# A change to a kernel

A Trainium2 kernel in Tile. Each change is traced through the code before it is run; then its result is given, and at the end why.

## The inputs

From the reference program:

~~~python
D_MODEL = 1024
BATCH = 1
SEQ = 2048
DEPTH = 1
GRID_W = 64
NA_W = D_MODEL // 2
NA_HEAD_DIM = 64
NA_HEADS = NA_W // NA_HEAD_DIM
NA_KH = 8
NA_KW = 16
ML_W = D_MODEL // 2
ML_HEADS = 4
ML_HEAD_DIM = ML_W // ML_HEADS
MIX_W = NA_W + ML_W
ML_CHUNK = 64
CONV_W = 5
EPS = 1e-6
IN_SPLITS = (NA_W,) * 4 + (ML_W,) * 5 + (ML_HEADS,) * 4
IN_W = 4 * NA_W + 5 * ML_W + 4 * ML_HEADS
HEAD_DIM = 64
MIX_WIDTH = D_MODEL
FOURIER_WIDTH = MIX_WIDTH // 2
ATTN_WIDTH = MIX_WIDTH - FOURIER_WIDTH
N_FOURIER_GROUPS = FOURIER_WIDTH // HEAD_DIM
N_SLOTS = ATTN_WIDTH // HEAD_DIM
DILATED_CONFIGS = ((128, 1), (512, 4), (2048, 16))
N_CFG = len(DILATED_CONFIGS)
N_ATTN_HEADS = N_SLOTS * N_CFG
QKV_WIDTH = N_ATTN_HEADS * HEAD_DIM
IN_WIDTH = 2 * FOURIER_WIDTH + 3 * QKV_WIDTH + ATTN_WIDTH
SPLIT_POINTS = tuple(int(p) for p in np.cumsum([FOURIER_WIDTH, FOURIER_WIDTH, QKV_WIDTH, QKV_WIDTH, QKV_WIDTH]))
NORM_EPS = 1e-6
MASK_VALUE = -1e30
_drawn_inputs = setup_inputs
def setup_inputs(seed=0):
    out = dict(first_inputs(seed))
    for name, value in second_inputs(seed + 1).items():
        if name != "x":
            out[name + "_2"] = value
    return out
def setup_inputs(seed=0):
    import zlib
    import numpy as np
    out = dict(_drawn_inputs(seed))
    spreads = {}
    factors = {'b_ada': 3.652,
     'norm_w': 2.731,
     'conv_b': 8.0,
     'rpb': 8.0,
     'ml_norm_w': 3.635,
     'norm_w_2': 6.355,
     'q_norm_w_2': 8.0,
     'k_norm_w_2': 8.0}
    for name, (base, spread) in spreads.items():
        noise = np.random.default_rng([zlib.crc32(name.encode()), seed]).standard_normal(out[name].shape)
        drawn = base * np.exp(spread * noise) if base else spread * noise
        out[name] = __import__('jax').numpy.asarray(drawn.astype(out[name].dtype))
    for name, factor in factors.items():
        out[name] = (out[name] * factor).astype(out[name].dtype)
    return out
~~~

## The kernel

This version passes the check below. Parts that the changes do not touch are left out, as marked.

~~~python
from contextlib import ExitStack
import numpy as np
import concourse.bass as bass
import concourse.tile as tile
from concourse import bass_isa, mybir
from concourse._compat import with_exitstack
F32 = mybir.dt.float32
F16 = mybir.dt.float16
BF = mybir.dt.bfloat16
I32 = mybir.dt.int32
AF = mybir.ActivationFunctionType
OP = mybir.AluOpType
AX = mybir.AxisListType
PSUM = bass.MemoryType.PSUM
T = 2048
D = 1024
NT = T // 128
KT = D // 128
EPS = 1e-6
# ... lines 20 to 24 left out
def merge(*streams):
    streams = [list(x) for x in streams if x]
    total = [sum(c for c, _ in x) or 1.0 for x in streams]
    done = [0.0] * len(streams)
    pos = [0] * len(streams)
    out = []
    while True:
        best = None
        for i, x in enumerate(streams):
            if pos[i] < len(x):
                f = (done[i] + 0.5 * x[pos[i]][0]) / total[i]
                if best is None or f < best[0]:
                    best = (f, i)
        if best is None:
            return out
        i = best[1]
        out.append(streams[i][pos[i]])
        done[i] += streams[i][pos[i]][0]
        pos[i] += 1
# ... lines 44 to 51 left out
class Arena:
# ... lines 53 to 55 left out
    def take(self, want, top=False):
        n = -(-want // 32) * 32
        fit = [i for i, (o, m) in enumerate(self.free) if m >= n]
        if not fit:
            raise MemoryError(f"{n} words, free {self.free}")
        i = fit[-1 if top else 0]
        o, m = self.free[i]
        if m == n:
            self.free.pop(i)
        else:
            self.free[i] = (o, m - n) if top else (o + n, m - n)
        return Buf(self, o + m - n if top else o, n, want)
# ... lines 68 to 81 left out
    def done(self):
        self.a.give(self.o, self.n)
class Ring:
    def __init__(self, arena, n, words):
        self.all = arena.take(n * words)
        o = self.all.o
        self.b = [Buf(arena, o + i * words, words) for i in range(n)]
        self.i = -1
    def next(self):
        self.i += 1
        return self.b[self.i % len(self.b)]
    def done(self):
        self.all.done()
@with_exitstack
def tile_kernel(ctx: ExitStack, tc: tile.TileContext, A, out):
    nc = tc.nc
    pe, act, dve, pool, sp = nc.tensor, nc.scalar, nc.vector, nc.gpsimd, nc.sync
    big = ctx.enter_context(tc.tile_pool(name="big", bufs=1))
    sm = ctx.enter_context(tc.tile_pool(name="sm", bufs=4))
    dram = ctx.enter_context(tc.tile_pool(name="dram", bufs=1, space=bass.MemoryType.DRAM))
# ... lines 102 to 108 stand in the diff
        if name in DBG:
            return DBG[name]
        return dram.tile(shape, dt, name=name)
    vh_d = dbuf("vh_d", [T, 1024], F16)
    o_na = dbuf("o_na", [T, 512])
    y_d = dbuf("y_d", [T, D])
# ... lines 115 to 117 left out
    ub_d = dbuf("ub_d", [8, T])
    gate_d = dbuf("gate_d", [1, D])
    x2_d = dbuf("x2_d", [T, D])
# ... lines 121 to 132 stand in the diff
        return st().bitcast(BF)
    def mm(o, l, r, first, last, **k):
        LAST[0] = pe.matmul(o, lhsT=l, rhs=r, start=first, stop=last, **k)
    def mark(s):
        MARKS.append((s, LAST[0].ins.name))
    def stt(o, a, s, b, op0, op1, e=None):
        (e or dve).scalar_tensor_tensor(o, a, s, b, op0=op0, op1=op1)
    def tt(o, a, b, op, e=None):
        (e or dve).tensor_tensor(out=o, in0=a, in1=b, op=op)
    def ts(o, a, s1, s2, op0, op1=None, e=None):
        if op1 is None:
            (e or dve).tensor_scalar(o, a, s1, None, op0=op0)
        else:
            (e or dve).tensor_scalar(o, a, s1, s2, op0=op0, op1=op1)
    def bcast(ap, n=128):
        return bass.AP(tensor=ap.tensor, offset=ap.offset, ap=[[0, n]] + [list(p) for p in ap.ap])
    def small(tag, n, bufs=2, dt=F32):
        return sm.tile([128, n], dt, tag=tag, name=tag, bufs=bufs)
    def tiles(ap):
        return ap.rearrange("(t p) c -> p t c", p=128)
    def const(name, shape, src):
        t = big.tile(shape, src.dtype, name=name)
        sp.dma_start(out=t, in_=src)
# ... lines 156 to 177 stand in the diff
        ts(m, am, lo, 1e30, OP.max, OP.min)
        ts(p.bitcast(I32), m.bitcast(I32), 0x7F800000, None, OP.bitwise_and)
        ts(s_out.bitcast(I32), p.bitcast(I32), -1, (254 + up) << 23, OP.mult, OP.add)
        ts(u_out, p, 2.0 ** -up, None, OP.mult)
    class WUnit:
        def __init__(self, src, cols, uh, mult=None, rows=None):
            self.src, self.cols, self.uh, self.mult, self.rows = src, cols, uh, mult, rows
            self.n = sum(n for _, n in cols)
        def load(self):
            self.raw = ar.take(KT * self.n, True)
            self.rv = self.raw.t[:, :KT * self.n].rearrange("p (k n) -> p k n", n=self.n)
            v = self.src.rearrange("(k p) c -> p k c", p=128)
            o = 0
            for c0, n in self.cols:
                sp.dma_start(out=self.rv[:, :, o:o + n], in_=v[:, :, c0:c0 + n])
                o += n
        def prep(self):
            step = min(KT, max(1, 1024 // self.n))
            ch = [(k, min(KT, k + step)) for k in range(0, KT, step)]
            L = []
            def begin():
                self.am = small("am", 8)
            L.append(begin)
            for i, (a, b) in enumerate(ch):
# ... lines 202 to 208 stand in the diff
                    else:
                        dve.tensor_reduce(out=self.am[:, a:b], in_=v, axis=AX.X, op=OP.max,
                                          apply_absolute_value=True)
                L.append(f)
            def scale():
                m, r = small("wm", 1), small("wr", 1)
                n = len(ch)
                if self.rows is not None:
                    n = KT
                    tt(self.am, self.am, self.rows[1], OP.mult)
                dve.tensor_reduce(out=m, in_=self.am[:, :n], axis=AX.X, op=OP.max)
                pool.partition_all_reduce(r, m, 128, bass_isa.ReduceOp.max)
                self.s, self.u, self.c = small("ws", 1, 4), small("wu", 1, 4), small("wc", 1, 8)
                if self.rows is None:
                    self.mx = small("wx", 1, 4)
                    dve.tensor_copy(out=self.mx, in_=r)
                pow2(r, self.s, self.u, 14)
                if self.uh is None:
                    dve.tensor_copy(out=self.c, in_=self.u)
                elif isinstance(self.uh, float):
# ... lines 229 to 253 left out
        def stream(self):
            return [(0.01, self.load), (8.0, lambda: None)] + self.prep()
        def now(self):
            self.load()
            run(self.prep())
        def done(self):
            self.pair.done()
    def run(L):
        for _, f in L:
            f()
    def mm_list(kind, a, w, c0, c1):
# ... lines 265 to 270 left out
        for k in range(KT):
            wh, wl = w.hi[:, k, c0:c1], w.lo[:, k, c0:c1]
            hh, hl = HP[:, 0, k, sl], HP[:, 1, k, sl]
# ... lines 274 to 278 left out
    def group(kind, a, w, evac, c0=0, c1=None, parts=3):
        box = {}
        L = []
        per = 24 // parts
        n = 512 if kind == "ch" else (c1 or w.n) - c0
        for q in range(parts):
            def f(q=q):
                if q == 0:
                    box["p"] = pj()
                o = box["p"][:, :n]
                ops = mm_list(kind, a, w, c0, c1 or w.n)
                for i in range(per * q, per * q + per):
                    mm(o, ops[i][0], ops[i][1], i == 0, i == 23)
                if q == parts - 1:
                    evac(a, box["p"][:, :n])
            L.append((per * (n / 2.4 + 2.5), f))
        return L
    def tok_groups(w, evac, c0=0, c1=None, ts_=range(NT)):
# ... lines 297 to 301 left out
        sp.dma_start_transpose(out=dst, in_=src)
    def put_h(t, hh):
        turn(HP.rearrange("p s k n -> p (s k) n")[:, :, 128 * t:128 * t + 128], hh.rearrange("p s c -> p (s c)"))
# ... lines 305 to 310 left out
        sp.dma_start(out=xt[t], in_=A["x"][t * 128:(t + 1) * 128, :])
# ... lines 312 to 315 left out
    sp.dma_start(out=badb.t[:, :2048], in_=bcast(A["b_ada"][0:2048]))
    sp.dma_start(out=nwb.t[:, :1024], in_=bcast(A["norm_w"]))
    uh1 = big.tile([128, 1], F32, name="uh1")
    W = {}
# ... lines 320 to 339 left out
        act.activation(sq_dump(), xt[t], AF.Square, accum_out=ssq[:, t:t + 1])
        rsqrt(rx[:, t:t + 1], ssq[:, t:t + 1], 1.0 / D, EPS)
    def rows_build(t):
# ... lines 343 to 345 left out
        hh = hhr.next().h.rearrange("p (s c) -> p s c", s=2)
# ... lines 347 to 351 left out
    csil = big.tile([128, 8], F32, name="csil")
    ce = small("ce", 8, 1)
    act.activation(ce, ccol, AF.Exp, scale=-1.0)
# ... lines 355 to 362 left out
        sp.dma_start(out=ad[:, :2048], in_=A["w_ada"][k * 128:(k + 1) * 128, 0:2048])
# ... lines 364 to 381 left out
    act.activation(arow, arow, AF.Copy, scale=s1_)
    act.activation(brow_, brow_, AF.Copy, scale=s1_)
# ... lines 384 to 386 left out
    hhr = Ring(ar, 2, 1024)
# ... lines 388 to 391 left out
        sp.dma_start(out=r, in_=bcast(b_in[col:col + 256]))
        return r
    def v_evac(w, row, dst, c0):
        def f(t, p):
            s = st()[:, :w.n]
            stt(s, p, w.c, row, OP.mult, OP.add)
            sp.dma_start(out=dst[t * 128:(t + 1) * 128, c0:c0 + w.n], in_=s)
        return f
    LN = 14 * float(np.log(2.0))
    class Na:
# ... lines 402 to 425 left out
        def project(self, g):
            L = []
            for i in range(2):
                def evac(g, p, i=i):
                    s = st()
                    act.activation(s, p, AF.Identity, scale=self.c[:, i:i + 1], bias=self.b[:, i:i + 1])
                    d = (self.q, self.k)[i].h.rearrange("p (s t) -> p s t", s=2)
                    sl = slice(512 * g, 512 * g + 512)
                    dve.tensor_copy(out=d[:, 0, sl], in_=s)
                    tt(d[:, 1, sl], s, d[:, 0, sl], OP.subtract)
                L += group("ch", g, W["qk", self.p], evac, 128 * i, 128 * i + 128)
            return L
        def load(self):
# ... lines 439 to 460 left out
        def steps(self):
            S = {}
# ... lines 463 to 469 left out
            def a(i):
                R0, n, inner, c = geo(i)
                sp_ = [p2(), p2()]
                for x, y in ((0, 0), (0, 1), (1, 0)):
                    for n0, n1 in ((0, 512), (512, n)):
                        if n1 <= n0:
                            continue
                        for h in range(2):
                            hs = slice(64 * h, 64 * h + 64)
                            mm(sp_[h][:, n0:n1], q[hs, x, 128 * i:128 * i + 128],
                               kk[hs, y, 64 * R0 + n0:64 * R0 + n1], x + y == 0, x == 1)
                for h in range(2):
                    sc, nm, sm_ = scr.next().t, small("nm", 2, 6), small("sme", 1, 8)
                    b = self.bt[h].t
                    bb = b[:, 1024:1600] if inner else b[:, 64 * c:64 * c + 512]
                    dve.tensor_tensor_reduce(out=sc[:, :n], in0=sp_[h][:, :n], in1=bb, op0=OP.add, op1=OP.min,
                                             accum_out=nm[:, 0:1], scale=self.nu, scalar=3e38)
# ... lines 487 to 493 stand in the diff
                    S[i, h] = (PT, sm_)
            def c(h):
                def f(i):
                    R0, n, inner, cc = geo(i)
                    PT, sm_ = S.pop((i, h))
                    o = pt()
                    nt = -(-n // 128)
                    for t in range(nt):
                        kp = min(128, n - 128 * t)
                        for x, y in ((0, 0), (0, 1), (1, 0)):
                            mm(o[:, 0:64], PT[0:kp, 5 * x + t, :], self.V4[0:kp, R0 // 2 + t, h, y],
                               t + x + y == 0, t == nt - 1 and x == 1)
                    rs = small("rs", 1, 4)
                    dve.reciprocal(rs, sm_)
                    if h == 0:
                        S["o", i] = wk.tile([128, 134], F32, tag="o2", name="os", bufs=4)
                    os_ = S["o", i]
                    ts(os_[:, 64 * h:64 * h + 64], o[:, 0:64], rs, nvu, OP.mult, OP.mult)
                    if h == 1:
                        sp.dma_start(out=o_na[128 * i:128 * i + 128, 128 * self.p:128 * self.p + 128],
                                     in_=os_[:, 0:128])
                return f
            return pipeline(list(range(NT)), [(0, 1450, a), (1, 440, c(0)), (1, 440, c(1))])
        def done(self):
            for s in [self.q, self.k, self.v] + self.bt:
                s.done()
# ... lines 520 to 522 left out
    sp.dma_start(out=rv, in_=bcast(b_in[1024:1536]))
# ... lines 524 to 534 left out
        sp.dma_start(out=vh_d[t * 128:(t + 1) * 128, :].rearrange("p (h s d) -> p h s d", h=8, s=2), in_=o)
# ... lines 536 to 541 left out
    for t in range(NT):
        def nxt(t=t):
# ... lines 544 to 560 left out
    scr, phr, ptr = Ring(ar, 4, 576), Ring(ar, 3, 640), Ring(ar, 4, 640)
# ... lines 562 to 564 left out
    def gate_groups():
# ... lines 566 to 569 left out
        def evac(t, p):
            stt(G[:, 16 * t:16 * t + 16], p, W["g"].c, grow, OP.mult, OP.add)
        L = [(1.0, pre)]
        for t in range(NT):
            L += group("tok", t, W["g"], evac, parts=1)
        return L
    def mv_groups(i):
        box = {}
        def evac(t, p):
            if "r" not in box:
                box["r"] = v_evac(W["mv", i], brow(3072 + 256 * i), v_ml, 256 * i)
            box["r"](t, p)
        return tok_groups(W["mv", i], evac) + [(1.0, W["mv", i].done)]
    for p in range(4):
        if p < 3:
            fill = [(1.0, na[p + 1].pre)]
            for g in range(4):
                fill += na[p + 1].project(g)
            fill += [(1.0, W["qk", p + 1].done)]
            if p < 2:
                nx = W["qk", p + 2].stream()
            else:
                nx = W["mv", 0].stream()
# ... lines 593 to 599 stand in the diff
            W["qk", 0].done()
        na[p].done()
    mark("ml0")
    for b_ in (scr, phr, ptr):
        b_.done()
    scr, ptr = Ring(ar, 4, 516), Ring(ar, 2, 512)
    gsl = ar.take(1200)
    ubr, cnb = Ring(ar, 2, 512), ar.take(516)
    G = gsl.t[:, 0:288]
    COL = gsl.t[:, 288:800].rearrange("p (q n h d) -> p q n h d", q=4, n=NT, h=4)
# ... lines 610 to 612 left out
    class Ml:
        def __init__(self, h):
            self.h = h
        def project(self):
            w, h = W["mq", self.h], self.h
            L = []
            def pre():
                self.qk = [ar.take(2064), ar.take(2064)]
                for s in self.qk:
# ... lines 622 to 630 left out
            for i in range(2):
                def evac(g, p, i=i):
                    act.activation(self.qk[i].t[:, 2 + 512 * g:514 + 512 * g], p, AF.Identity, scale=w.c,
                                   bias=bmqk[:, 4 * i + h:4 * i + h + 1])
# ... lines 635 to 651 left out
        def tr(self):
# ... lines 653 to 659 left out
            def f(g):
                p = pt()
                for j in range(4):
                    c0 = 128 * (4 * g + j)
                    pe.transpose(p[:, 128 * j:128 * j + 128], self.qk[1].t[:, c0:c0 + 128], ident)
                act.activation(self.kt.t[:, 512 * g:512 * g + 512], p, AF.Copy, scale=128.0 ** -0.5)
# ... lines 666 to 668 left out
        def steps(self):
# ... lines 670 to 672 left out
            S = {}
# ... lines 674 to 679 left out
            def a(n):
# ... lines 681 to 687 left out
                for d in range(2):
                    c0 = 128 * ch[d]
# ... lines 690 to 707 left out
            def b(n):
# ... lines 709 to 711 left out
                X = buf[:, 256:514].rearrange("p (d e) -> p d e", d=2)
                cur = box.get("cn")
                new = cnb.t[:, 258 * (n % 2):258 * (n % 2) + 258].rearrange("p (d e) -> p d e", d=2)
                for d in range(2):
                    c0 = 128 * ch[d]
# ... lines 717 to 873 left out
    def gate_tanh(key, col0, dst, full):
        def one(i):
            box = {}
            w = W[key, i]
            def evac(t, p):
                if "r" not in box:
                    box["r"] = brow(col0 + 256 * i)
                z = st()
                stt(z[:, 0:256], p, w.c, box["r"], OP.mult, OP.add)
                act.activation(z[:, 256:512], z[:, 0:256], AF.Tanh, scale=0.5)
                o = z[:, 256:512]
                if full:
                    stt(z[:, 0:256], o, 1.0, z[:, 0:256], OP.add, OP.mult)
                    o = z[:, 0:256]
                sp.dma_start(out=dst[128 * t:128 * t + 128, 256 * i:256 * i + 256], in_=o)
            return tok_groups(w, evac) + [(1.0, w.done)]
        return one
    def na_gate(i):
        box = {}
        w = W["nz", i]
        def evac(t, p):
            if t == 0:
                box["r"] = brow(1536 + 256 * i)
            sl = slice(128 * t, 128 * t + 128)
            z, o = st(), rows2.next().t
            sp.dma_start(out=o, in_=o_na[sl, 256 * i:256 * i + 256])
            stt(z[:, 0:256], p, w.c, box["r"], OP.mult, OP.add)
            act.activation(z[:, 256:512], z[:, 0:256], AF.Tanh, scale=0.5)
            stt(z[:, 0:256], z[:, 256:512], 1.0, z[:, 0:256], OP.add, OP.mult)
            stt(o, z[:, 0:256], 0.5, o, OP.mult, OP.mult)
            sp.dma_start(out=y_d[sl, 256 * i:256 * i + 256], in_=o)
        return tok_groups(w, evac) + [(1.0, w.done)]
# ... lines 906 to 908 left out
    run(gate_groups() + [(1.0, W["g"].done)])
    run(merge(ml[0].project(), gate_rows(), W["o", 0].stream()))
    mark("ml")
    run(merge(og(0), ml[0].tr(), W["o", 1].stream()))
    plan = [
        merge(og(1), W["mq", 1].stream()) + merge(ml[1].project(), W["z", 0].stream()),
# ... lines 915 to 921 stand in the diff
        others = [plan[h]]
        if h:
            run(ml[h].tr())
            others.append(ml[h - 1].post())
        run(merge(ml[h].steps(), *others))
# ... lines 927 to 953 stand in the diff
    stt(nw2a, nw2, -1.0, nw2, OP.mult, OP.max)
    def unit2(cols):
        return WUnit(w2, cols, UH2, rows=(nw2, nw2a))
    class Mix:
# ... lines 958 to 963 stand in the diff
            pow2(am, s, u, 14)
            yy = self.yy.next().h.rearrange("p (s c) -> p s c", s=2)
            act.activation(yy[:, 0], y, AF.Copy, scale=s)
# ... lines 967 to 984 stand in the diff
    fnb = ar.take(1024)
    fnr = fnb.t
    sp.dma_start(out=fnr, in_=bcast(A["final_norm_w"]))
    mark("p10")
    xr, yr = Ring(ar, 5, 1024), Ring(ar, 2, 1024)
    yyr, ytr, hhr = Ring(ar, 1, 1024), Ring(ar, 2, 1024), Ring(ar, 1, 1024)
    mix = Mix(wo, yyr, ytr)
    X = {}
    def res(ap, e):
        return ap[128 * e:128 * e + 128]
    def o_loady(t):
        y = yr.next().t[:, :1024]
        sp.dma_start(out=y, in_=res(y_d, t))
        X[t] = y
    def o_split(t):
        mix.split(t, X.pop(t))
# ... lines 1001 to 1023 stand in the diff
        sp.dma_start(out=res(u_d, t), in_=s)
    def u_group(t):
# ... lines 1026 to 1040 stand in the diff
        o = 512 * c + 128 * p
        uw.append(unit2([(1024 + o, 128), (2560 + o, 128), (4096 + o, 128)]))
    uw[0].load()
    KS, VS = 2.0 ** 11, 2.0 ** -20
    C1, C2, C3 = (float(np.cos(2 * np.pi * j / 16)) for j in (1, 2, 3))
    ftb = ar.take(2944)
    sp.dma_start(out=ftb.t, in_=A["ftab"])
# ... lines 1048 to 1051 left out
    ABs = ar.take(1024)
# ... lines 1053 to 1055 left out
    ab = ar.take(512)
    cs_t = ab.t[:, 0:256]
    sp.dma_start(out=cs_t, in_=A["dft64"])
    wf = ab.t[:, 256:512].rearrange("p (t d) -> p t d", d=64)
    sp.dma_start(out=wf, in_=A["w_fourier_2"].rearrange("(t p) d -> p t d", p=128))
    for ct in range(4):
        p = pt()
        mm(p[:, 0:64], cs_t[:, 0:128], wf[:, ct], True, True)
        mm(p[:, 64:128], cs_t[:, 128:256], wf[:, ct], True, True)
        for g in range(2):
            gs_ = slice(64 * g, 64 * g + 64)
            dve.tensor_copy(out=AA[gs_, ct, 64 * g:64 * g + 64], in_=p[gs_, 0:64])
            ts(BB[gs_, ct, 64 * g:64 * g + 64], p[gs_, 64:128], -1.0, None, OP.mult)
    ab.done()
# ... lines 1070 to 1075 stand in the diff
        def __init__(self, ct):
            self.ct = ct
        def steps(self):
            ct = self.ct
            Ls = []
            B = {}
            def blk(x, j0, j1=None):
                return x[:, 128 * j0:128 * (j0 + 1 if j1 is None else j1)]
            def load():
                self.U = ar.take(2048)
                B["U"] = self.U.t
                sp.dma_start(out=self.U.t.rearrange("p (t c) -> p t c", t=NT),
                             in_=tiles(u_d)[:, :, 128 * ct:128 * ct + 128])
            Ls.append((1, load))
            def s1():
                self.G = ar.take(2048)
                B["G"] = self.G.t
                U, G_ = B["U"], B["G"]
                tt(blk(G_, 0, 8), blk(U, 0, 8), blk(U, 8, 16), OP.add)
                tt(blk(U, 8, 16), blk(U, 0, 8), blk(U, 8, 16), OP.subtract)
            Ls.append((1000, s1))
            def s2():
                U, G_ = B["U"], B["G"]
                tt(blk(U, 0, 4), blk(G_, 0, 4), blk(G_, 4, 8), OP.add)
                tt(blk(U, 4, 8), blk(G_, 0, 4), blk(G_, 4, 8), OP.subtract)
                tt(blk(G_, 12, 14), blk(U, 0, 2), blk(U, 2, 4), OP.add)
                tt(blk(G_, 4), blk(U, 0), blk(U, 2), OP.subtract)
                tt(blk(G_, 0), blk(G_, 12), blk(G_, 13), OP.add)
                tt(blk(G_, 8), blk(G_, 12), blk(G_, 13), OP.subtract)
                tt(blk(G_, 12), blk(U, 1), blk(U, 3), OP.subtract)
                tt(blk(U, 0), blk(U, 5), blk(U, 7), OP.subtract)
                tt(blk(U, 1), blk(U, 5), blk(U, 7), OP.add)
                stt(blk(G_, 2), blk(U, 0), C2, blk(U, 4), OP.mult, OP.add)
                stt(blk(G_, 6), blk(U, 0), -C2, blk(U, 4), OP.mult, OP.add)
                stt(blk(G_, 10), blk(U, 1), C2, blk(U, 6), OP.mult, OP.add)
                stt(blk(G_, 14), blk(U, 1), C2, blk(U, 6), OP.mult, OP.subtract)
            Ls.append((2000, s2))
            def s3():
# ... lines 1114 to 1120 stand in the diff
                stt(e, p2_, C2, b0, OP.mult, OP.add)
                stt(f, p2_, -C2, b0, OP.mult, OP.add)
                ts(g, p3_, C3, None, OP.mult)
                stt(g, p1_, C1, g, OP.mult, OP.add)
                ts(h, p3_, -C1, None, OP.mult)
                stt(h, p1_, C3, h, OP.mult, OP.add)
                tt(blk(G_, 1), e, g, OP.add)
                tt(blk(G_, 7), e, g, OP.subtract)
                tt(blk(G_, 3), f, h, OP.add)
                tt(blk(G_, 5), f, h, OP.subtract)
            Ls.append((2000, s3))
            def s3b():
                U, G_ = B["U"], B["G"]
                q1, q2, q3 = (blk(U, j) for j in range(3, 6))
                b4 = blk(U, 12)
                e, f, g, h = (blk(U, j) for j in (9, 10, 11, 13))
                stt(e, q2, C2, b4, OP.mult, OP.add)
                stt(f, q2, C2, b4, OP.mult, OP.subtract)
# ... lines 1139 to 1148 left out
            def s4(k1):
                G_ = B["G"]
# ... lines 1151 to 1178 left out
            def s5(g):
                p = pt()
                for i in range(4):
                    c0 = 512 * g + 128 * i
# ... lines 1183 to 1195 left out
    class Dil:
# ... lines 1197 to 1202 left out
        def project(self):
            w = uw[self.i]
            Ls = []
            S = {}
            r, nb, L = self.r, self.nb, self.L
            nk = 128 if nb == 1 else 512
            def pre():
# ... lines 1210 to 1228 left out
                ts(s_, s_, KS, None, OP.mult)
                ts(self.b[:, :nk], self.b[:, :nk], s_, None, OP.mult)
                self.un = small("qbu", 2, 3)
                for h in range(2):
                    ts(self.un[:, h:h + 1], u_, -sg[h] / KS, None, OP.mult)
                self.vu = small("vu", 1, 3)
                ts(self.vu, w.c, 1.0 / VS, None, OP.mult)
                S["qr"] = qr
            Ls.append((1.0, pre))
            def evac(n, t, p):
                j = n % 4
                if j == 0:
                    S["qk"] = qk4r.next().t[:, :1024].rearrange("p (j c) -> p j c", j=4)
                    S["ss"] = small("ss16", 16)
                act.activation(S["qk"][:, j], p[:, 0:256], AF.Copy, scale=w.c)
                sq = st()[:, 0:256]
                act.activation(sq, p[:, 0:256], AF.Square, scale=w.c)
                v = p[:, 256:384].rearrange("p (h d) -> p h d", h=2)
                hi, lo = self.V4[:, n, :, 0], self.V4[:, n, :, 1]
                act.activation(hi, v, AF.Copy, scale=VS)
                stt(lo, v, VS, hi, OP.mult, OP.subtract)
# ... lines 1250 to 1272 stand in the diff
                e, n0 = divmod(512 * c, L)
                q0 = e * self.Lq + self.Lq - L + n0
                for h in range(2):
                    if r == 16:
                        d = self.Q[:, h, 512 * c:512 * c + 512]
                    else:
                        d = self.Q[:, h, q0:q0 + 512]
                    turn(d.rearrange("p (j n) -> p j n", j=4), o[:, 512 * h:512 * h + 512])
                turn(self.K[:, 4 * c:4 * c + 4].rearrange("p t x n -> p (t x) n"), o[:, 1024:2560])
                if nb > 1 and n0 + 512 == L:
                    q0 = e * self.Lq
# ... lines 1284 to 1290 stand in the diff
            r, L, nb = self.r, self.L, self.nb
            nw = 1 if nb == 1 else 2
            W_ = 128 * nw
            items = [(e, i) for e in range(r) for i in range(nb)]
            S = {}
            bs = self.b[:, :(128 if nb == 1 else 512)]
            def key_tiles(e, i):
                if nb == 1:
                    return [e]
                return [e * nb, e * nb + nb - 1] if i == 0 else [e * nb + i - 1, e * nb + i]
            def span(it, x, hs=slice(0, 128)):
                a = key_tiles(*it)
                if len(a) == 1:
                    return self.K[hs, a[0], x, :]
                return self.K[hs, a[0]:a[1] + 1:a[1] - a[0], x, :]
            def query(it, h, hs=slice(0, 128)):
# ... lines 1307 to 1317 stand in the diff
                    hs = slice(64 * h, 64 * h + 64)
                    mm(sv, query(it, h, hs), span(it, 2, hs), False, True)
# ... lines 1320 to 1326 stand in the diff
                for h in range(2):
                    co = W_ * h
                    act.activation(P[:, co:co + W_], P[:, co:co + W_], AF.Exp, scale=-1.0,
# ... lines 1330 to 1336 stand in the diff
            def c(it):
                e, i = it
                PT, o = S.pop(it)
                p = pt()
                kt = key_tiles(*it)
                for h in range(2):
                    ov = p[:, 64 * h:64 * h + 64]
                    for j, t in enumerate(kt):
                        for x, y in ((0, 0), (0, 1), (1, 0)):
                            mm(ov, PT[:, x, h, j], self.V4[:, t, h, y], j + x + y == 0, j == nw - 1 and x == 1)
                act.activation(o[:, 0:128], p[:, 0:128], AF.Copy, scale=self.vu)
                dst = a_d[self.c].rearrange("(l e) u c -> e l u c", e=r)[e, :, self.p, :]
                if nb == 1:
                    sp.dma_start(out=dst, in_=o[:, 0:132])
                elif i == 0:
                    sp.dma_start(out=dst[L - 64:L], in_=o[0:64, 0:132])
                    sp.dma_start(out=dst[0:64], in_=o[64:128, 0:132])
                else:
                    sp.dma_start(out=dst[128 * i - 64:128 * i + 64], in_=o[:, 0:132])
            return pipeline(items, [(0, 218 * nw, a), (2, 176 * nw, c)])
        def done(self):
            self.S.done()
# ... lines 1359 to 1388 left out
    def gf(i):
        cs = slice(256 * i, 256 * i + 256)
        def load(t):
            G2[t] = ffr.next().t
            sp.dma_start(out=G2[t], in_=f_d[128 * t:128 * t + 128, cs])
        def evac(t, p):
            s = G2.pop(t)
            z = silu2(wgf[i], p)
            stt(s, z, 0.5, s, OP.mult, OP.mult)
            sp.dma_start(out=y_d[128 * t:128 * t + 128, cs], in_=s)
# ... lines 1399 to 1416 left out
    mix = Mix(wo2, yyr, ytr)
    A3 = {}
    def f_load(t):
        sl = slice(128 * t, 128 * t + 128)
        x, y = xr.next().t, yr.next().t
        a3 = a3r.next().t.rearrange("p (c u n) -> p c u n", c=3, u=4)
        for c in range(3):
            sp.dma_start(out=a3[:, c], in_=a_d[c][sl])
        sp.dma_start(out=y[:, 0:512], in_=y_d[sl, 0:512])
        sp.dma_start(out=x, in_=x2_d[sl, :])
        X[t] = (x, y)
        A3[t] = a3
    def f_merge(t):
        a3 = A3[t]
        nm, ss = a3[:, :, :, 130:132], a3[:, :, :, 128:130]
        M = sm.tile([128, 4, 2], F32, tag="M", name="M", bufs=2)
        w = sm.tile([128, 3, 4, 2], F32, tag="mw", name="mw", bufs=2)
        d = sm.tile([128, 3, 4, 2], F32, tag="md", name="md", bufs=2)
        tt(M, nm[:, 0], nm[:, 1], OP.min)
        tt(M, M, nm[:, 2], OP.min)
        tt(w, M[:, None].to_broadcast([128, 3, 4, 2]), nm, OP.subtract)
        act.activation(w, w, AF.Exp)
        tt(d, w, ss, OP.mult)
        tt(M, d[:, 0], d[:, 1], OP.add)
        tt(M, M, d[:, 2], OP.add)
        dve.reciprocal(M, M)
        ts(M, M, 0.5, None, OP.mult)
# ... lines 1444 to 1450 stand in the diff
    def ga_group(t):
        for i in range(2):
            def evac(t, p, i=i):
                z = silu2(wga[i], p)
                o0 = A3[t][:, 0, 2 * i:2 * i + 2, 0:128]
                tt(X[t][1][:, 512 + 256 * i:768 + 256 * i].rearrange("p (u c) -> p u c", u=2),
                   z.rearrange("p (u c) -> p u c", u=2), o0, OP.mult)
            run(group("tok", t, wga[i], evac))
    def f_split(t):
        mix.split(t, X[t][1])
    def f_out(t):
        x, y = X.pop(t)
        sp.dma_start(out=out[128 * t:128 * t + 128, :], in_=x)
    f_load(0)
    run(pipeline(list(range(NT)), [
        (0, 1, lambda t: f_load(t + 1) if t + 1 < NT else None), (0, 1, f_merge), (0, 1, ga_group),
        (0, 1, f_split),
        (1, 1, lambda t: mix.mul(t, 0, X[t][0])), (1, 1, lambda t: mix.mul(t, 1, X[t][0])), (1, 1, f_out)]))
def _tables():
# ... lines 1470 to 1506 left out
    ss = np.block([[np.sin(th), z], [z, np.sin(th)]]) * nrm
# ... lines 1508 to 1542 left out
~~~

## The check

Each version is built for the chip and then run in the instruction-level simulator with its race detector on. The run must end, and the outputs must be finite and agree with the reference within bounds. A version can fail by a data race, a semaphore race, a deadlock, NaN or inf, wrong values, a read of memory that it has not written, or a refusal by the build. The simulator fills memory that was never written with NaN and refuses most reads of bytes that still belong to an earlier tile. Tile gives a tile its slot at its first write; tiles of one tag take their slots in the order in which the code first writes them, while other ready work may be reordered; a deadlock over slots is found when the kernel is built. The race detector takes semaphore waits and drains, with what follows from them, as order. Queue order serves between TensorE's matmuls and transposes, except in the row-tile case below; on another engine it does not order a compute instruction's write after an earlier compute instruction's read, whatever the distance. It also counts as data races, when nothing orders them, two engines on one PSUM bank and 32-partition quadrant, reads included; two matmuls from different row tiles of one tiling mode into one bank and quadrant; and two Pool instructions in which different Q7 cores both read or both write the same 16 partitions, the cores being counted from each operand's start partition. A wait on an engine's compute instruction covers its earlier compute instructions. Most reads of SBUF or PSUM bytes last written under another tensor's name are refused, padding included.

## Change 1, to the kernel above

~~~diff
--- before.py
+++ after.py
@@ -102,7 +102,7 @@
     wk = ctx.enter_context(tc.tile_pool(name="wk", bufs=2))
     psx = ctx.enter_context(ExitStack())
     ps = psx.enter_context(tc.tile_pool(name="ps1", bufs=1, space=PSUM))
-    AW = 32128
+    AW = 32064
     ar = Arena(big.tile([128, AW], F32, name="arena"), AW)
     HP = big.tile([128, 2, KT, T], F16, name="hp")
     def dbuf(name, shape, dt=F32):
@@ -121,12 +121,13 @@
     u_d = dbuf("u_d", [T, 512])
     f_d = dbuf("f_d", [T, 512])
     a_d = [dbuf(f"a_d{c}", [T, 4, 132]) for c in range(3)]
+    npj = npt = 2
     def pj():
-        return ps.tile([128, 512], F32, tag="pj", name="pj", bufs=2)
+        return ps.tile([128, 512], F32, tag="pj", name="pj", bufs=npj)
     def p2():
         return ps.tile([128, 1024], F32, tag="s", name="s", bufs=2)
     def pt():
-        return ps.tile([128, 512], F32, tag="pt", name="pt", bufs=2)
+        return ps.tile([128, 512], F32, tag="pt", name="pt", bufs=npt)
     def st():
         return wk.tile([128, 512], F32, tag="st", name="st", bufs=3)
     def sq_dump():
@@ -156,22 +157,28 @@
         return t
     def col8(name, src):
         return const(name, [128, src.shape[0] // 128], src.rearrange("(j p) -> p j", p=128))
-    def rsqrt(dst, var, scale, eps, e=None):
-        e = e or dve
+    RC = 1.0 / (0.0703125 * 0.375)
+    def rsqrt(dst, var, scale, eps):
         n = dst.shape[-1]
         v, a, b = (small(f"r{x}{n}", n) for x in "vab")
         i = small(f"ri{n}", n, 2, I32)
-        ts(v, var, scale, eps, OP.mult, OP.add)
+        if isinstance(eps, float):
+            ts(v, var, scale * RC * RC, eps * RC * RC, OP.mult, OP.add)
+        else:
+            stt(v, var, scale * RC * RC, eps, OP.mult, OP.add)
         ts(i, v.bitcast(I32), 1, None, OP.logical_shift_right)
-        ts(i, i, -1, 0x5F3759DF, OP.mult, OP.add)
-        cur = i.bitcast(F32)
-        for it in range(3):
-            nxt = dst if it == 2 else b
-            tt(a, cur, cur, OP.mult, e)
-            tt(a, a, v, OP.mult, e)
-            ts(a, a, -0.5, 1.5, OP.mult, OP.add, e)
-            tt(nxt, a, cur, OP.mult, e)
-            cur = nxt
+        ts(i, i, -1, 0x5F3759DF - (1 << 31), OP.mult, OP.add)
+        y = i.bitcast(F32)
+        for z, c, d in ((a, -10.0 / 3, 5.0), (dst, None, -64.0 / 3)):
+            if n == 1:
+                stt(b, y, v, y, OP.mult, OP.mult)
+            else:
+                tt(b, y, y, OP.mult)
+                tt(b, b, v, OP.mult)
+            if c is not None:
+                stt(b, b, c, b, OP.add, OP.mult)
+            stt(z, b, d, y, OP.add, OP.mult)
+            y = z
     def pow2(am, s_out, u_out, up, lo=1e-30):
         n = am.shape[-1]
         m, p = small(f"pw{n}", n, 4), small(f"pp{n}", n, 4)
@@ -202,7 +209,7 @@
                 def f(i=i, a=a, b=b):
                     v = self.rv[:, a:b]
                     if self.mult is not None:
-                        tt(v, v, self.mult()[:, None, :].to_broadcast([128, b - a, self.n]), OP.mult)
+                        tt(v, v, self.mult()[:, None, :].to_broadcast([128, b - a, self.n]), OP.mult, pool)
                     if self.rows is None:
                         dve.tensor_reduce(out=self.am[:, i:i + 1], in_=v, axis=AX.XY, op=OP.max,
                                           apply_absolute_value=True)
@@ -487,7 +494,7 @@
                     ts(nm[:, 1:2], nm[:, 0:1], LN, None, OP.add)
                     act.activation(sc[:, :n], sc[:, :n], AF.Exp, scale=-1.0, bias=nm[:, 1:2], accum_out=sm_)
                     Q = phr.next().h.rearrange("p (s n) -> p s n", s=2)
-                    dve.tensor_copy(out=Q[:, 0, :n], in_=sc[:, :n])
+                    act.activation(Q[:, 0, :n], sc[:, :n], AF.Copy)
                     tt(Q[:, 1, :n], sc[:, :n], Q[:, 0, :n], OP.subtract)
                     PT = ptr.next().h.rearrange("p (x n) -> p x n", n=128)
                     turn(PT, Q.rearrange("p s n -> p (s n)"))
@@ -593,7 +600,26 @@
             run(merge(na[p].steps(), merge(fill, nx) + na[p + 1].load()))
         else:
             rows_ = Ring(ar, 2, 256)
-            fill = merge(mv_groups(0), W["mv", 1].stream())
+            gate_b = ar.take(1024)
+            gate = gate_b.t
+            sp.dma_start(out=gate, in_=bcast(A["b_ada"][2048:3072]))
+            def gate_half(i):
+                gs = [ar.take(512) for _ in range(KT)]
+                def load():
+                    for k, g_ in enumerate(gs):
+                        c0 = 2048 + 512 * i
+                        sp.dma_start(out=g_.t, in_=A["w_ada"][128 * k:128 * k + 128, c0:c0 + 512])
+                def mul():
+                    p_ = pj()
+                    for k, g_ in enumerate(gs):
+                        mm(p_, csil[:, k:k + 1].to_broadcast([128, 128]), g_.t, k == 0, k == KT - 1)
+                        g_.done()
+                    tt(gate[:, 512 * i:512 * i + 512], gate[:, 512 * i:512 * i + 512], p_, OP.add)
+                return [(1.0, load), (7000.0, mul)]
+            gl = [gate_half(i) for i in range(2)]
+            wo = [WUnit(A["w_out"], [(256 * i, 256)], None, lambda i=i: gate[:, 256 * i:256 * i + 256])
+                  for i in range(4)]
+            fill = merge(mv_groups(0), W["mv", 1].stream(), gl[0] + gl[1])
             fill += merge(mv_groups(1), W["g"].stream() + W["mq", 0].stream())
             run(merge(na[p].steps(), fill))
         if p == 0:
@@ -915,7 +941,7 @@
         merge(zg(0), W["z", 1].stream()) + merge(zg(1), W["mq", 2].stream())
         + merge(ml[2].project(), W["mq", 3].stream()),
         merge(ml[3].project(), W["nz", 0].stream()),
-        merge(na_gate(0), W["nz", 1].stream()) + na_gate(1),
+        merge(na_gate(0), W["nz", 1].stream()) + merge(na_gate(1), wo[0].stream() + wo[1].stream()),
     ]
     rows2 = Ring(ar, 2, 256)
     for h in range(4):
@@ -927,27 +953,8 @@
     for b in (gsl, ubr, cnb, scr, ptr, rows_, rows2):
         b.done()
     mark("p10prep")
-    gs = [ar.take(2048) for _ in range(4)]
-    for i, s in enumerate(gs):
-        sp.dma_start(out=s.t.rearrange("p (k c) -> p k c", k=2),
-                     in_=A["w_ada"][256 * i:256 * i + 256, 2048:3072].rearrange("(k p) c -> p k c", p=128))
-    gp = p2()
-    for half in range(2):
-        for k in range(KT):
-            c0 = (k % 2) * 1024 + 512 * half
-            mm(gp[:, 512 * half:512 * half + 512], csil[:, k:k + 1].to_broadcast([128, 128]),
-               gs[k // 2].t[:, c0:c0 + 512], k == 0, k == KT - 1)
-    gate_b = ar.take(1024)
-    gate = gate_b.t
-    sp.dma_start(out=gate, in_=bcast(A["b_ada"][2048:3072]))
-    tt(gate, gate, gp, OP.add)
-    for s in gs:
-        s.done()
-    wo = [WUnit(A["w_out"], [(512 * i, 512)], None, lambda i=i: gate[:, 512 * i:512 * i + 512]) for i in range(2)]
-    wo[0].load()
     run(ml[3].post())
-    run(wo[0].prep())
-    wo[1].now()
+    run(wo[2].stream() + wo[3].stream())
     gate_b.done()
     UH2 = 2.0 ** -9
     nw2a = big.tile([128, 8], F32, name="nw2a")
@@ -958,6 +965,9 @@
         def __init__(self, ws, yy, yt):
             self.ws, self.yy, self.yt = ws, yy, yt
             self.S = {}
+            self.wc = small("mixc", len(ws), 1)
+            for i, w in enumerate(ws):
+                dve.tensor_copy(out=self.wc[:, i:i + 1], in_=w.c)
         def split(self, t, y):
             am, s, u = small("yam", 1), small("ys", 1, 3), small("yu", 1, 4)
             dve.tensor_reduce(out=am, in_=y, axis=AX.X, op=OP.max, apply_absolute_value=True)
@@ -967,18 +977,22 @@
             stt(yy[:, 1], y, s, yy[:, 0], OP.mult, OP.subtract)
             yt = self.yt.next().h.rearrange("p (s k n) -> p s k n", s=2, k=KT)
             turn(yt.rearrange("p s k n -> p (s k) n"), yy.rearrange("p s c -> p (s c)"))
-            self.S[t] = (yt, u)
-        def mul(self, t, i, x):
-            yt, u = self.S[t]
-            w = self.ws[i]
+            c = small("yc", len(self.ws), 4)
+            ts(c, self.wc, u, None, OP.mult)
+            self.S[t] = (yt, c)
+        def mul(self, t, j, x):
+            yt, c = self.S[t]
+            n = self.ws[0].n
             p = pj()
-            for k in range(KT):
-                mm(p, yt[:, 0, k, :], w.hi[:, k, :], k == 0, False)
-                mm(p, yt[:, 0, k, :], w.lo[:, k, :], False, False)
-                mm(p, yt[:, 1, k, :], w.hi[:, k, :], False, k == KT - 1)
-            c = small("yc", 1, 4)
-            tt(c, u, w.c, OP.mult)
-            stt(x[:, 512 * i:512 * i + 512], p, c, x[:, 512 * i:512 * i + 512], OP.mult, OP.add)
+            for i in range(512 * j // n, 512 * (j + 1) // n):
+                w = self.ws[i]
+                o = p[:, n * i - 512 * j:n * (i + 1) - 512 * j]
+                for k in range(KT):
+                    mm(o, yt[:, 0, k, :], w.hi[:, k, :], k == 0, False)
+                    mm(o, yt[:, 0, k, :], w.lo[:, k, :], False, False)
+                    mm(o, yt[:, 1, k, :], w.hi[:, k, :], False, k == KT - 1)
+                xs = x[:, n * i:n * (i + 1)]
+                stt(xs, o, c[:, i:i + 1], xs, OP.mult, OP.add)
     w2 = A["w_in_2"]
     wu = unit2([(0, 512)])
     wu.now()
@@ -1001,23 +1015,27 @@
     def o_loadx(t):
         X[t] = xr.next().t[:, :1024]
         sp.dma_start(out=X[t], in_=res(A["x"], t))
+    eps2 = big.tile([128, 2], F32, name="eps2")
+    dve.memset(eps2[:, 0:1], EPS * RC * RC)
+    dve.memset(eps2[:, 1:2], EPS * RC * RC * UH2 * UH2)
     def o_norm(t):
-        x = X[t]
-        s1, r1 = small("s1", 1), small("r1", 1)
-        act.activation(sq_dump(), x, AF.Square, accum_out=s1)
-        rsqrt(r1, s1, 1.0 / D, EPS, dve)
-        stt(x, x, r1, fnr, OP.mult, OP.mult)
-        sp.dma_start(out=res(x2_d, t), in_=x)
-    def o_h(t):
-        x = X.pop(t)
-        s2, r2 = small("s2", 1), small("r2", 1)
-        act.activation(sq_dump(), x, AF.Square, accum_out=s2)
-        rsqrt(r2, s2, 1.0 / D, EPS, dve)
-        ts(r2, r2, 1.0 / UH2, None, OP.mult)
-        hh = hhr.next().h.rearrange("p (s c) -> p s c", s=2)
-        act.activation(hh[:, 0], x, AF.Copy, scale=r2)
-        stt(hh[:, 1], x, r2, hh[:, 0], OP.mult, OP.subtract)
-        put_h(t, hh)
+        s, r = small("s12", 2), small("r12", 2)
+        if t in (0, NT):
+            dve.memset(s, 1.0)
+        if t < NT:
+            act.activation(sq_dump(), X[t], AF.Square, accum_out=s[:, 0:1])
+        if t:
+            act.activation(sq_dump(), X[t - 1], AF.Square, scale=UH2, accum_out=s[:, 1:2])
+        rsqrt(r, s, 1.0 / D, eps2)
+        if t < NT:
+            stt(X[t], X[t], r[:, 0:1], fnr, OP.mult, OP.mult)
+            sp.dma_start(out=res(x2_d, t), in_=X[t])
+        if t:
+            x = X.pop(t - 1)
+            hh = hhr.next().h.rearrange("p (s c) -> p s c", s=2)
+            act.activation(hh[:, 0], x, AF.Copy, scale=r[:, 1:2])
+            stt(hh[:, 1], x, r[:, 1:2], hh[:, 0], OP.mult, OP.subtract)
+            put_h(t - 1, hh)
     def u_evac(t, p):
         s = st()
         act.activation(s, p, AF.Copy, scale=wu.c)
@@ -1026,15 +1044,15 @@
         run(group("tok", t, wu, u_evac))
     run(pipeline(list(range(NT)), [
         (0, 1, o_loady), (2, 1, o_loadx), (1, 1, o_split), (5, 1, u_group),
-        (2, 1, lambda t: mix.mul(t, 0, X[t])), (2, 1, lambda t: mix.mul(t, 1, X[t])),
-        (3, 1, o_h), (2, 1, o_norm)]))
+        (2, 1, lambda t: mix.mul(t, 0, X[t])), (2, 1, lambda t: mix.mul(t, 1, X[t])), (2, 1, o_norm),
+        (3, 1, lambda t: o_norm(NT) if t == NT - 1 else None)]))
     for w in wo + [wu]:
         w.done()
     for r in (xr, yr, yyr, ytr, hhr, fnb):
         r.done()
     mark("four")
-    qk4r, ops, ub0 = Ring(ar, 1, 1024), Ring(ar, 1, 1280), ar.take(7936)
-    scr, phr, ptr = Ring(ar, 3, 512), Ring(ar, 2, 512), Ring(ar, 3, 512)
+    qk4r, ops, ub0 = Ring(ar, 2, 1024), Ring(ar, 1, 1280), ar.take(7936)
+    scr, phr, ptr = Ring(ar, 2, 512), Ring(ar, 2, 512), Ring(ar, 3, 512)
     uw = []
     for i in range(12):
         c, p = divmod(i, 4)
@@ -1070,6 +1088,7 @@
     run(uw[0].prep())
     psx.close()
     ps = psx.enter_context(tc.tile_pool(name="ps2", bufs=1, space=PSUM))
+    npj, npt = 2, 2
     def p1():
         return ps.tile([128, 512], F32, tag="s1", name="s1", bufs=4)
     class Four:
@@ -1114,7 +1133,7 @@
                 U, G_ = B["U"], B["G"]
                 for n in range(1, 4):
                     tt(blk(U, n - 1), blk(U, 8 + n), blk(U, 16 - n), OP.subtract)
-                    tt(blk(U, n + 2), blk(U, 8 + n), blk(U, 16 - n), OP.add)
+                    tt(blk(U, n + 2), blk(U, 8 + n), blk(U, 16 - n), OP.add, pool)
                 p1_, p2_, p3_ = (blk(U, j) for j in range(3))
                 b0, b4 = blk(U, 8), blk(U, 12)
                 e, f, g, h = (blk(U, j) for j in (9, 10, 11, 13))
@@ -1250,23 +1269,28 @@
                 dve.tensor_reduce(out=S["ss"][:, 4 * j:4 * j + 4], in_=sq.rearrange("p (h d) -> p h d", d=64),
                                   axis=AX.X, op=OP.add)
                 if j == 3:
-                    rr = small("rr16", 16)
-                    rsqrt(rr, S["ss"], 1.0 / 64, EPS)
-                    kc = rr.rearrange("p (j x) -> p j x", x=4)[:, :, 2:4]
-                    ts(kc, kc, KS, None, OP.mult)
-                    split(n // 4, S["qk"], rr)
-            def split(c, qk, rr):
+                    S["qk", n // 4] = S["qk"], S["ss"]
+            def norm(c):
+                qk, ss = S["qk", c]
+                rr = small("rr16", 16)
+                rsqrt(rr, ss, 1.0 / 64, EPS)
+                kc = rr.rearrange("p (j x) -> p j x", x=4)[:, :, 2:4]
+                ts(kc, kc, KS, None, OP.mult)
                 h16 = qk.rearrange("p j (h d) -> p (j h) d", d=64)
                 tt(h16, h16, rr[:, :, None].to_broadcast([128, 16, 64]), OP.mult)
-                q, k = qk[:, :, 0:128], qk[:, :, 128:256]
+                q = qk[:, :, 0:128]
                 tt(q, q, S["qr"][:, None, :].to_broadcast([128, 4, 128]), OP.mult)
-                o = ops.next().h
+            def split_q(c):
+                q = S["qk", c][0][:, :, 0:128].rearrange("p j (h d) -> p j h d", d=64)
+                S["o", c] = o = ops.next().h
                 oq = o[:, 0:1024].rearrange("p (h j x d) -> p j h x d", h=2, j=4, x=2)
-                ok = o[:, 1024:2560].rearrange("p (j x d) -> p j x d", j=4, d=64)
-                q, k = (x.rearrange("p j (h d) -> p j h d", d=64) for x in (q, k))
                 for h in range(2):
                     act.activation(oq[:, :, h, h], q[:, :, h], AF.Copy)
                     tt(oq[:, :, h, 1 - h], q[:, :, h], oq[:, :, h, h], OP.subtract)
+            def split_k(c):
+                k = S["qk", c][0][:, :, 128:256].rearrange("p j (h d) -> p j h d", d=64)
+                o = S["o", c]
+                ok = o[:, 1024:2560].rearrange("p (j x d) -> p j x d", j=4, d=64)
                 act.activation(ok[:, :, 0:4:2], k, AF.Copy)
                 act.activation(ok[:, :, 1:4:2], k, AF.Copy)
                 tt(ok[:, :, 4:6], k, ok[:, :, 0:4:2], OP.subtract)
@@ -1284,7 +1308,13 @@
                     pool.tensor_copy(out=self.Q[:, :, q0:q0 + 64], in_=self.Q[:, :, q0 + L:q0 + L + 64])
             for e in range(r):
                 for n in range(nb):
-                    Ls += group("tok", (e + 128 * r * n, r), w, lambda t, p, n=e * nb + n: evac(n, t, p))
+                    t = e * nb + n
+                    Ls += group("tok", (e + 128 * r * n, r), w, lambda _, p, n=t: evac(n, _, p))
+                    for d, f in ((4, norm), (5, split_q), (6, split_k)):
+                        if t >= d and (t - d) % 4 == 0:
+                            Ls.append((1.0, lambda f=f, c=(t - d) // 4: f(c)))
+            for f in (norm, split_q, split_k):
+                Ls.append((1.0, lambda f=f: f(3)))
             Ls.append((1.0, w.done))
             return Ls
         def steps(self):
@@ -1307,11 +1337,11 @@
                 q0 = it[0] * self.Lq + 128 * it[1]
                 return self.Q[hs, h, q0:q0 + 128]
             def a(it):
-                s = [p1(), p1()]
+                s = [p1()[:, 0:W_] for _ in range(2)]
                 o = wk.tile([128, 134], F32, tag="o2", name="o2", bufs=4)
                 P = scr.next().t
                 for h in range(2):
-                    sv = s[h][:, 0:W_]
+                    sv = s[h]
                     if nw == 2:
                         sv = sv.rearrange("p (t n) -> p t n", t=2)
                     mm(sv, query(it, h), span(it, h), True, False)
@@ -1320,7 +1350,7 @@
                 var = 256 if nb > 1 and it[1] == 0 else 0
                 for h in range(2):
                     co = W_ * h
-                    dve.tensor_tensor_reduce(out=P[:, co:co + W_], in0=s[h][:, 0:W_], in1=bs[:, var:var + W_],
+                    dve.tensor_tensor_reduce(out=P[:, co:co + W_], in0=s[h], in1=bs[:, var:var + W_],
                                              op0=OP.add, op1=OP.min, accum_out=o[:, 130 + h:131 + h],
                                              scale=self.un[:, h:h + 1], scalar=3e38)
                 ts(o[:, 132:134], o[:, 130:132], LN, None, OP.add)
@@ -1330,7 +1360,7 @@
                                    bias=o[:, 132 + h:133 + h], accum_out=o[:, 128 + h:129 + h])
                 Q = phr.next().h[:, :4 * W_].rearrange("p (s n) -> p s n", s=2)
                 dve.tensor_copy(out=Q[:, 0], in_=P[:, :2 * W_])
-                tt(Q[:, 1], P[:, :2 * W_], Q[:, 0], OP.subtract)
+                tt(Q[:, 1], P[:, :2 * W_], Q[:, 0], OP.subtract, pool)
                 PT = ptr.next().h[:, :4 * W_].rearrange("p (x n) -> p x n", n=128)
                 turn(PT, Q.rearrange("p s n -> p (s n)"))
                 S[it] = (PT.rearrange("p (s h j) n -> p s h j n", s=2, h=2), o)
@@ -1444,7 +1474,7 @@
         tt(w, w, M[:, None].to_broadcast([128, 3, 4, 2]), OP.mult)
         for c in range(3):
             o = a3[:, c, :, 0:128].rearrange("p u (h d) -> p u h d", h=2)
-            tt(o, o, w[:, c, :, :, None].to_broadcast([128, 4, 2, 64]), OP.mult)
+            tt(o, o, w[:, c, :, :, None].to_broadcast([128, 4, 2, 64]), OP.mult, dve if c == 0 else pool)
         o0 = a3[:, 0, :, 0:128]
         tt(o0, o0, a3[:, 1, :, 0:128], OP.add)
         tt(o0, o0, a3[:, 2, :, 0:128], OP.add)
~~~

### Trace

1. Hunks, in order.
- a. `AW` 32128 to 32064.
- b. `npj`, `npt` replace literal `bufs=2` on tags `pj`, `pt`.
- c. `rsqrt` rewritten; tags `rv/ra/rb/ri`; `eps` may be a tile.
- d. `WUnit.prep` multiply by `mult()` moves to `pool`.
- e. Na copy `Q[:, 0]` moves to `act`.
- f. Gate built at p = 3: `gate_b`, sixteen `gs` of 512 words, tag `pj`; `wo` becomes four 256-column units.
- g. `plan[3]` streams `wo[0]`, `wo[1]`.
- h. Old gate block removed; `wo[2]`, `wo[3]` streamed.
- i. `Mix.wc` (tag `mixc`), tag `yc`, several groups per `pj` bank.
- j. `eps2`; `o_norm` absorbs `o_h`; tags `s12`, `r12`.
- k. Pipeline stages; `qk4r` 2 buffers, `scr` 2.
- l. `npj, npt` again; one Fourier add to `pool`.
- m. Dil `norm`, `split_q`, `split_k` deferred.
- n. `p1()` slices; `Q[:, 1]` and the `f_merge` products for c = 1, 2 to `pool`.

2. Hunks a, b, l. PSUM `bufs` stay 2, so the banks are unchanged. The arena shrinks by 256 bytes per partition; the new small tags roughly use that up. The total needs left-out pools and cannot be formed.

3. Hunk c, the seed. `0x5F3759DF - (1 << 31)` = 1597463007 − 2147483648 = −550020641, which is the pattern 0xDF3759DF. With i = bits(v) >> 1, the result is (0x5F3759DF − i) − 2^31, whose low 32 bits are the usual seed with the sign bit set. So y = −s/√v, with s within about 3.5% of 1. The Trainium skill, "VectorE: DVE Perf Modes", says integer operands are computed in fp32; the rounding is about 2^-24 relative, small for a seed. The value lies inside int32.

4. Hunk c, the iteration. First pass: b = s² =: t; `stt(b, b, c, b, add, mult)` gives t² − 10t/3; z = (t² − 10t/3 + 5)·y. At t = 1 the factor is 8/3, so a ≈ −(8/3)/√v; this is (8/3)·(15 − 10t + 3t²)/8, the third-order step. Error about 2.5·0.035³ ≈ 1e-4. Second pass: b = 64/9·u², z = (64u²/9 − 64/3)·y; at u = 1 this is (−128/9)(−8/3)/√v = (1024/27)/√v, positive. The slope of u³/9 − u/3 vanishes at u = 1, error about 1.5e-8. RC = 1/(0.0263671875) = 37.926 = 1024/27. As v = RC²·(var·scale + eps), √v carries RC and the result is 1/√(var·scale + eps). For n = 1, `stt(b, y, v, y)` takes `v` as a [128,1] fp32 scalar: (y·v)·y, correct. The arithmetic holds.

5. Hunk j. Column 1: `Square, scale=UH2` accumulates UH2²·Σx²; v = RC²·UH2²·(Σx²/D + EPS) with `eps2[:, 1:2]`, so r = rsqrt/UH2, equal to the removed `ts(r2, r2, 1.0 / UH2)`. `eps2` is fully written by two memsets before `o_norm(0)`. Is `s` read unwritten? At t = 0 column 1 and at t = 16 column 0 have no accumulate, and `if t in (0, NT): dve.memset(s, 1.0)` covers both. At t = 5 both columns are written. `X[t - 1]` was normalised in place by `o_norm(t-1)`, as `o_h` required. `X.pop(15)` happens in `o_norm(16)`, lag 3, one tick after `o_norm(15)`. `u_group(t)` at lag 5 follows `put_h(t)` at tick t+3. At most X[t−1] and X[t] are live in the five-deep `xr`.

6. Hunk f, the arena. `gl = [gate_half(i) for i in range(2)]` takes all sixteen `gs` at once: 8192 words plus 1024 for `gate_b`. `take` raises `MemoryError` if nothing fits. Live then: scr 2304, phr 1920, ptr 2560, `rows_` 512, na[3] buffers (sizes left out), `mv` units, whose `raw` is 8·256 = 2048 words each. The known sum is 16512 of 32064; the remainder is in left-out lines. Each `g_.done()` runs after its `mm` is traced, so later writes to those words follow the read in program order on one tile, which Tile tracks. `load` precedes `mul` in each list and `merge` keeps stream order.

7. Hunk f, PSUM and values. `mul` takes `pj()` possibly while a `mv` group holds one across its three parts: two live, `bufs=2`. `mul` writes eight matmuls and its `tt` in one closure, so its slot frees without later work. The open `mv` group sits in the other tile, another bank, so `k == 0` does not clear its bits. gate = b_ada[2048:3072] + Σ_k csil·w_ada columns 2048+512i, matching the removed block. `tt` has one PSUM input on `dve`.

8. Hunks d, g, h. `mult()` reads `gate[:, 256i:256i+256]`, written at p = 3, and `gate_b.done()` comes after `wo[3]`'s prep. With n = 256, `step` = 4, two chunks, broadcast [128,4,256]. The `pool` multiply is all SBUF, all operands start at partition 0, so each core keeps its own 16 partitions. Its Pool neighbour, `partition_all_reduce`, is separated by `dve` reduces that wait on the multiply, and the reduce feeds `m`; order follows from waits. Tag `wc` has 8 slots: `wo[0..3].c` are written before `wu.now()`, and live to the `Mix.__init__` copy after it. Live: four `wo`, `wu`, plus `nz` units finished earlier: five of eight. `ws`, `wu` tags (4 slots) are consumed inside prep, partly by left-out lines.

9. Hunk i. For `wo`, n = 256: j = 0 gives i = 0, 1 at columns 0:256 and 256:512; j = 1 gives i = 2, 3 at the same columns. Do two groups in one bank clash? Group 1's `k == 0` clears bits after group 0 has closed; per the Trainium skill, "PSUM — Partial Sum Buffer", that clears bits, not data. The `stt` reading 0:256 and group 1's matmuls touch one bank from two engines; both are in one tile, whose same-bank pairs of two engines Tile serialises. `wc` is [128,4], `c` = wc·u with `u` a [128,1] scalar. The second `Mix(wo2)` calls `small("mixc", len(ws), 1)`; its shape follows `len(wo2)`, left out; the tag is sized to the maximum, and the first tile's last reader is in the earlier pipeline. `yc` has 4 slots; `split` leads `mul` by one tick, two live.

10. Hunk m. Tiles t = 0..15. `norm` fires at t = 4, 8, 12 for c = 0, 1, 2; `split_q` at 5, 9, 13; `split_k` at 6, 10, 14; c = 3 runs after the loop. `S["qk", c]` is set at n = 4c+3, before 4c+4. `qk4r` has 2 buffers: chunk 0's buffer is rewritten at n = 8, after `split_k(0)` at 6; chunk 1's at 12, after 10. `ss16` has 2 slots: chunk 2 is first written at n = 8, after `norm(0)` at 4. `ops` has one buffer: `split_q(1)` at 9 follows `split_k(0)` and its transposes at 6. The string key `S["qk"]` and tuple keys do not collide. Arena: +1024 − 512 words.

11. Hunks k, e, n. `scr` with 2 buffers: `P` is written and last read inside `a(it)`, so reuse two items later is an ordinary write after read. The `act` copy of fp32 to fp16 is legal. Pool operands in `s3`, Dil `a` and `f_merge` are SBUF, starting at partition 0; consecutive Pool products (c = 1, 2) use disjoint columns and the same core mapping. `s[h]` equals the old slice.

12. Weighing. No printed line gives a certain fault. Possible ones, by order met: arena exhaustion at the sixteen `gs` or the `wo` streams, then SBUF size, both resting on left-out sizes; then a slot cycle on `wc`-family tags. The riskiest new access is the two groups in one `pj` bank, closed by `k == 0` starting only after the earlier group ends and `stt` reading the same tile. The version is expected to pass.

Verdict before the run: it passes the check (chance of passing: 66 in 100).

### Result

The version passed the check.

## Why change 1 passed

A near version failed with a data race:

~~~text
PsumBankConflict: PSUM bank conflict (core 0): PE WRITE(s1_19067) and the earlier PE WRITE(s1_19067) both use PSUM bank 3, partitions 0-31, and nothing orders them: the earlier instruction is PE instruction #21461 and engine PE is only synchronized with PE instructions through #21379. PSUM collision: two Tensor Engine matmuls from different row tiles (stationary operands at SBUF partitions 0 and 64, tiling mode 64x128) write the same PSUM bank quadrant (partitions 0-127 and 0-127) without ordering. The PE array runs different row tiles of one tiling mode concurrently; on trn2 this is NRT error 1004 (PSUM_COLLISION) at 4 or more fp32 columns per matmul and silently wrong sums at 1-2 columns.
[cut]
~~~

From that version to this one:

~~~diff
--- before.py
+++ after.py
@@ -122,5 +122,5 @@
     f_d = dbuf("f_d", [T, 512])
     a_d = [dbuf(f"a_d{c}", [T, 4, 132]) for c in range(3)]
-    npj = 2
+    npj = npt = 2
     def pj():
         return ps.tile([128, 512], F32, tag="pj", name="pj", bufs=npj)
@@ -128,5 +128,5 @@
         return ps.tile([128, 1024], F32, tag="s", name="s", bufs=2)
     def pt():
-        return ps.tile([128, 512], F32, tag="pt", name="pt", bufs=2)
+        return ps.tile([128, 512], F32, tag="pt", name="pt", bufs=npt)
     def st():
         return wk.tile([128, 512], F32, tag="st", name="st", bufs=3)
@@ -1089,7 +1089,7 @@
     psx.close()
     ps = psx.enter_context(tc.tile_pool(name="ps2", bufs=1, space=PSUM))
-    npj = 3
+    npj, npt = 2, 2
     def p1():
-        return ps.tile([128, 512], F32, tag="s1", name="s1", bufs=3)
+        return ps.tile([128, 512], F32, tag="s1", name="s1", bufs=4)
     class Four:
         def __init__(self, ct):
@@ -1338,6 +1338,5 @@
                 return self.Q[hs, h, q0:q0 + 128]
             def a(it):
-                sb = p1()
-                s = [sb[:, 0:W_], sb[:, W_:2 * W_]]
+                s = [p1()[:, 0:W_] for _ in range(2)]
                 o = wk.tile([128, 134], F32, tag="o2", name="o2", bufs=4)
                 P = scr.next().t
~~~

The tightest place is the score stage of Dil `a(it)`. For each head it issues `mm(sv, query(it, h, hs), span(it, 2, hs), False, True)` with `hs = slice(64 * h, 64 * h + 64)`. The stationary operand starts at partition 0 for h = 0 and at partition 64 for h = 1, so these are two row tiles.

The near version wrote `sb = p1()` and `s = [sb[:, 0:W_], sb[:, W_:2 * W_]]`. With `W_` = 256 the halves are columns 0:256 and 256:512 of one 512-column bank. The message fits: both writes name `s1_19067`, bank 3, stationary partitions 0 and 64, tiling mode 64x128. The pair is likely these two 64-row matmuls, as the message quotes no source line.

The rule comes from the message, and the Trainium skill, "PSUM — Partial Sum Buffer", agrees: different row tiles must not write one bank and quadrant at once, even at disjoint columns. TensorE queue order does not cover them.

`s = [p1()[:, 0:W_] for _ in range(2)]` keeps it right. It calls `p1()` once per head, so two live tiles sit in two banks, and `bufs=4` holds two items. The kernel before the change had the same protection in `s = [p1(), p1()]`. This was a simulator pass; a chip run was not run.

The trace in hindsight. The trace never checked the real risk. Step 11 closed it with "`s[h]` equals the old slice", which is true but does not name row tiles or the two `p1()` calls. Step 12 ranked `Mix.mul` as riskiest instead. Steps 4, 9 and 10 carried the pass.

Step 5's count of two live tiles is stated for the `xr` buffers, and it holds there; the dictionary `X` also holds the `y` tiles that `o_loady` stores from lag 0, which come from `yr`.

Steps 2, 6, 8 and 9 rested on left-out sizes, and the tick order in step 5 on the left-out `pipeline`. The pass settles the arena space, the SBUF space and the `wc` slot doubts for the build and the simulator.

To carry over. When an edit changes how per-head score outputs are sliced from PSUM and the matmuls take stationary operands at partitions 0 and 64, count the `tile()` calls: two row tiles of one tiling mode must not write one bank and quadrant unless a wait or an explicit drain orders them; their own columns are not enough, and a PSUM tile for each is one cure.
